# A change to a kernel

A Trainium2 kernel in Tile. Each change is traced through the code before it is run; then its result is given, and at the end why.

## The inputs

From the reference program:

~~~python
D_MODEL = 2048
BATCH = 1
SEQ = 1024
DEPTH = 1
GRID_W = 64
CTX_LEN = 256
N_MIXERS = 2
N_HEADS = 16
HEAD_DIM = D_MODEL // N_HEADS
NA_MAX_ROWS = 8
NA_COLS = 16
CONV_WIDTH = 3
N_EXPERTS = 16
EC_FACTOR = 2
D_FF_EXPERT = D_MODEL // 2
N_MOD = 6
RMS_EPS = 1e-6
NEG_INF = -1e30
N_CONV_LAYERS = (DEPTH + N_MIXERS - 1) // N_MIXERS
N_NA_LAYERS = DEPTH // N_MIXERS
kernel_name = "hybrid_shortconv_natten_ecmoe_dit"
_drawn_inputs = setup_inputs
def setup_inputs(seed: int = 0) -> dict:
    key = jax.random.key(seed)
    ks = jax.random.split(key, 20)
    D, F, E = D_MODEL, D_FF_EXPERT, N_EXPERTS
    nrm = jax.random.normal
    return {
        'x': nrm(ks[0], (BATCH, SEQ, D), jnp.float32),
        'c': nrm(ks[1], (BATCH, D), jnp.float32),
        'ctx': nrm(ks[2], (BATCH, CTX_LEN, D), jnp.float32),
        'c_ctx': nrm(ks[3], (D,), jnp.float32),
        'w_ada': nrm(ks[4], (DEPTH, D, N_MOD * D), jnp.float32) * (0.5 * D ** -0.5),
        'b_ada': nrm(ks[5], (DEPTH, N_MOD * D), jnp.float32) * 0.01,
        'norm_g': 1.0 + 0.02 * nrm(ks[6], (DEPTH, 2, D), jnp.float32),
        'conv_w_in': nrm(ks[7], (N_CONV_LAYERS, D, 3 * D), jnp.float32) * D ** -0.5,
        'conv_w': nrm(ks[8], (N_CONV_LAYERS, CONV_WIDTH, D), jnp.float32) * CONV_WIDTH ** -0.5,
        'conv_w_out': nrm(ks[9], (N_CONV_LAYERS, D, D), jnp.float32) * D ** -0.5,
        'attn_w_qkv': nrm(ks[10], (N_NA_LAYERS, D, 3 * D), jnp.float32) * D ** -0.5,
        'attn_w_out': nrm(ks[11], (N_NA_LAYERS, D, D), jnp.float32) * D ** -0.5,
        'attn_rpb': 0.1 * nrm(ks[12], (N_NA_LAYERS, N_HEADS, 2 * NA_MAX_ROWS - 1, 2 * NA_COLS - 1), jnp.float32),
        'w_router': nrm(ks[13], (DEPTH, D, E), jnp.float32) * D ** -0.5,
        'w1': nrm(ks[14], (DEPTH, E, D, F), jnp.float32) * D ** -0.5,
        'w3': nrm(ks[15], (DEPTH, E, D, F), jnp.float32) * D ** -0.5,
        'w2': nrm(ks[16], (DEPTH, E, F, D), jnp.float32) * F ** -0.5,
        'final_g': 1.0 + 0.02 * nrm(ks[17], (D,), jnp.float32),
    }
def setup_inputs(seed=0):
    import zlib
    import numpy as np
    out = dict(_drawn_inputs(seed))
    spreads = {}
    factors = {'b_ada': 3.645, 'norm_g': 3.933, 'final_g': 2.823}
    for name, (base, spread) in spreads.items():
        noise = np.random.default_rng([zlib.crc32(name.encode()), seed]).standard_normal(out[name].shape)
        drawn = base * np.exp(spread * noise) if base else spread * noise
        out[name] = __import__('jax').numpy.asarray(drawn.astype(out[name].dtype))
    for name, factor in factors.items():
        out[name] = (out[name] * factor).astype(out[name].dtype)
    return out
~~~

## The kernel

This version passes the check below. Parts that the changes do not touch are left out, as marked.

~~~python
from contextlib import ExitStack
import concourse.bass as bass
import concourse.tile as tile
from concourse import mybir
from concourse._compat import with_exitstack
F32 = mybir.dt.float32
F32R = mybir.dt.float32r
BF16 = mybir.dt.bfloat16
I32 = mybir.dt.int32
AF = mybir.ActivationFunctionType
OP = mybir.AluOpType
AX = mybir.AxisListType
P = 128
N = 1024
D = 2048
E = 16
F = 1024
CAP = 128
NC_ = N // P
KD = D // P
KF = F // P
EPS = 1e-6
NSLOT = 41
def dram(t, offset, *dims):
    return bass.AP(tensor=t.tensor, offset=t.offset + offset, ap=[list(d) for d in dims])
@with_exitstack
def hybrid_layer(ctx: ExitStack, tc: tile.TileContext, x, c, w_ada, b_ada, norm_g, w_in, w_conv, w_out,
                 w_router, w1, w3, w2, final_g, out):
# ... lines 29 to 31 left out
    consts = ctx.enter_context(tc.tile_pool(name="consts", bufs=1))
    slots = ctx.enter_context(tc.tile_pool(name="slots", bufs=NSLOT))
    scratch = ctx.enter_context(tc.tile_pool(name="scratch", bufs=1, space=bass.MemoryType.DRAM))
    psum = ctx.enter_context(tc.tile_pool(name="psum", bufs=2, space=bass.MemoryType.PSUM))
    ctx.enter_context(tc.manual_schedule())
    def slot(dtype=F32, name="s"):
        return slots.tile([P, 1024], dtype, name=name, tag="s")
    def acc_bank():
        return psum.tile([P, 512], F32, name="acc", tag="acc", bufs=6)
    def tr_bank():
        return psum.tile([P, 512], F32, name="tr", tag="tr", bufs=2)
    mm = nc.tensor.matmul
    def v3(t, b=128):
        return t.rearrange("p (a b) -> p a b", b=b)
    def split(raw, hi=None, lo=None):
        hi = slot(F32R, "hi") if hi is None else hi
        lo = slot(F32R, "lo") if lo is None else lo
        nc.scalar.copy(hi, raw)
        nc.vector.tensor_sub(lo, raw, hi.bitcast(F32))
        return hi, lo
    def rsqrt(y, v, t):
        nc.scalar.activation(y, v, AF.Sqrt)
        nc.vector.reciprocal(y, y)
        nc.vector.tensor_mul(t, y, y)
        nc.vector.tensor_mul(t, t, v)
        nc.vector.tensor_scalar(t, t, -0.5, 1.5, op0=OP.mult, op1=OP.add)
        nc.vector.tensor_mul(y, y, t)
    ident = consts.tile([P, P], F32, name="ident")
    iot = consts.tile([P, P], F32, name="iot")
    nc.gpsimd.iota(iot, pattern=[[1, P]], base=0, channel_multiplier=-1, allow_small_or_imprecise_dtypes=True)
    nc.vector.tensor_scalar(ident, iot, 0.0, None, op0=OP.is_equal)
    before = consts.tile([P, P], BF16, name="before")
    nc.vector.tensor_scalar(before, iot, 0.0, None, op0=OP.is_gt)
    ones_b = consts.tile([P, P], BF16, name="ones_b")
    nc.vector.memset(ones_b, 1.0)
    ones = consts.tile([P, 1], F32, name="ones")
    nc.vector.memset(ones, 1.0)
    slot_ids = iot
# ... lines 70 to 92 stand in the diff
    S1 = consts.tile([P, KD], F32, name="S1")
    G2 = consts.tile([P, KD], F32, name="G2")
    S2 = consts.tile([P, KD], F32, name="S2")
    def w4(name):
        return wp.tile([P, 1024], F32, name=name, tag="w4", bufs=6)
    ada1_acc, ada1_raw = {}, {}
    def load_ada1(i):
# ... lines 100 to 110 stand in the diff
            nc.sync.dma_start(v3(t, 256), dram(w_ada, q * 4 * P * 6 * D + m * D + g * 256,
                                               [6 * D, P], [P * 6 * D, 4], [1, 256]))
            ada1_raw[i].append(t)
    def load_win(h):
        n, half = divmod(h, 2)
        j, part = divmod(n, 3)
        col = (2, 1, 0)[part] * D + j * P
        t = slot(name="wraw")
        nc.sync.dma_start(v3(t), dram(w_in, half * 8 * P * 3 * D + col, [3 * D, P], [P * 3 * D, 8], [1, P]))
        return t
# ... lines 121 to 135 stand in the diff
        whl[h] = split(raws.pop(h))
    def conv_in_mm(banks, h, k8, first, last):
        whi, wlo = whl[h]
        k = (h % 2) * 8 + k8
        ws, wl = whi[:, k8 * P:(k8 + 1) * P], wlo[:, k8 * P:(k8 + 1) * P]
        for i, (w, hh) in enumerate(((ws, hhi[k]), (ws, hlo[k]), (wl, hhi[k]))):
# ... lines 142 to 200 stand in the diff
    ada_raw, ada_acc = {}, {}
    def ada_load(i):
        if i >= len(ada_loads):
            return
        u, kk = ada_loads[i]
        m, q = ada_units[u]
        col = m * D + q * 512
        if kk == 0:
            a = wp.tile([P, 512], F32, name="ada_acc")
            nc.gpsimd.memset(a, 0.0)
            nc.gpsimd.dma_start(a[0:1], dram(b_ada, col, [512, 1], [1, 512]))
            ada_acc[u] = a
        t = w4("ada_raw").rearrange("p (a b) -> p a b", b=512)
        nc.sync.dma_start(t, dram(w_ada, kk * 2 * P * 6 * D + col, [6 * D, P], [P * 6 * D, 2], [1, 512]))
        ada_raw[i] = t
    def ada_use(i):
        if i < 0 or i >= len(ada_loads):
            return
        u, kk = ada_loads[i]
        m, q = ada_units[u]
        t, a = ada_raw.pop(i), ada_acc[u]
        for r in range(2):
            k = 2 * kk + r
            nc.vector.scalar_tensor_tensor(a, t[:, r], silu_c[:, k:k + 1], a, op0=OP.mult, op1=OP.add)
        if kk < 7:
            return
        ps = tr_bank()
        if m in (2, 5):
            mm(ps[0:1], ones, a, start=True, stop=True)
            row = a[0:1]
            nc.scalar.copy(row, ps[0:1])
            nc.gpsimd.dma_start(mods[(m == 5):(m == 5) + 1, q * 512:(q + 1) * 512], row)
        else:
            for i in range(4):
                mm(ps[:, i:i + 1], a[:, i * P:(i + 1) * P], ones, start=True, stop=True)
            s = slice(4 * q, 4 * q + 4)
            if m == 3:
                nc.vector.tensor_copy(S2[:, s], ps[:, :4])
            else:
                nc.vector.scalar_tensor_tensor(G2[:, s], ps[:, :4], 1.0, ng2[:, s], op0=OP.add, op1=OP.mult)
    zd = scratch.tile([KD, P, N], F32, name="zd")
    conv = {}
    def evac(n):
        j, part = divmod(n, 3)
        bk = banks.pop(n)
        if part == 0:
            u = w4("u")
            for b in range(2):
                nc.scalar.copy(u[:, b * 512:(b + 1) * 512], bk[b])
            conv[j] = u
        elif part == 1:
            u = conv[j]
            for b in range(2):
                s = slice(b * 512, (b + 1) * 512)
                nc.vector.tensor_mul(u[:, s], bk[b], u[:, s])
            t = w4("cv")
            nc.vector.tensor_scalar(t, u, wc(1, j), None, op0=OP.mult)
            nc.vector.scalar_tensor_tensor(t[:, 1:], u[:, :N - 1], wc(0, j), t[:, 1:], op0=OP.mult, op1=OP.add)
            nc.vector.scalar_tensor_tensor(t[:, :N - 1], u[:, 1:], wc(2, j), t[:, :N - 1], op0=OP.mult, op1=OP.add)
# ... lines 260 to 269 left out
        raws[h] = load_win(h)
# ... lines 271 to 279 left out
    def wo_load():
# ... lines 281 to 283 left out
        pt, q, kp = wo_seq[i]
# ... lines 285 to 288 left out
    def wo_split():
# ... lines 290 to 292 left out
        wo[wo_seq[i]] = split(wraw.pop(i))
        wo_n[1] += 1
    def z_load(pt, kp):
        t = slot(name="zraw")
        nc.sync.dma_start(v3(t, 512),
                          zd[2 * kp:2 * kp + 2, :, pt * 512:(pt + 1) * 512].rearrange("k p t -> p k t"))
        zraw[pt, kp] = t
    def z_split(pt, kp):
        zhl[pt, kp] = split(zraw.pop((pt, kp)))
    def x_load(pt, q):
        xq_t[pt, q] = []
        for i in range(2):
            t = slot(name="xq")
            nc.sync.dma_start(v3(t, 512), dram(x, (pt * 4 + 2 * i) * P * D + q * 512, [D, P], [P * D, 2], [1, 512]))
            xq_t[pt, q].append(t)
    pre = []
    for kp in range(7):
        pre.append((lambda kp=kp: z_load(0, kp)))
        if kp:
            pre.append((lambda kp=kp: z_split(0, kp - 1)))
        if kp in (1, 2, 3, 4):
            pre.append(wo_load)
        if kp in (4, 5):
            pre.append(wo_split)
    pre.append(lambda: z_split(0, 6))
    pre.append(lambda: x_load(0, 0))
# ... lines 319 to 322 left out
    for h in range(6, NH):
        n, half = divmod(h, 2)
        if h + LA < NH:
            raws[h + LA] = load_win(h + LA)
        for _ in range(2):
# ... lines 328 to 330 left out
        if h + 2 < NH:
            win_split(h + 2)
        if half == 0:
            banks[n] = [acc_bank(), acc_bank()]
        for k8 in range(8):
            conv_in_mm(banks[n], h, k8, half == 0 and k8 == 0, half == 1 and k8 == 7)
            if h >= LAST:
                for _ in range(2):
                    if pre:
                        pre.pop(0)()
        whl.pop(h)
        if half:
            evac(n)
    while pre:
        pre.pop(0)()
    z_load(0, 7)
    work.close()
# ... lines 348 to 354 stand in the diff
    for k in range(KD):
        mm(ps[:, :E], S2[:, k:k + 1].to_broadcast([P, P]), wr[:, k], start=k == 0, stop=k == KD - 1)
    rbias = consts.tile([P, E], F32, name="rbias")
    nc.vector.tensor_copy(rbias, ps[:, :E])
    g1b = big.tile([P, D], F32, name="g1b", bufs=1)
    nc.gpsimd.dma_start(g1b, mods[0:1].to_broadcast([P, D]))
    x1d = scratch.tile([N, D], F32, name="x1d")
    accd = scratch.tile([N, D], F32, name="accd")
    def out_mm(bank, ch, q, k):
        pt, i = divmod(ch, 4)
        zh, zl = zhl[pt, k // 2]
        wh, wl = wo[pt, q, k // 2]
        zs = slice((k % 2) * 512 + i * P, (k % 2) * 512 + (i + 1) * P)
        ws = slice((k % 2) * 512, (k % 2 + 1) * 512)
        mm(bank, zh[:, zs], wh[:, ws], start=k == 0, stop=False)
        mm(bank, zh[:, zs], wl[:, ws], start=False, stop=False)
        mm(bank, zl[:, zs], wh[:, ws], start=False, stop=k == KD - 1)
    ss2 = consts.tile([P, NC_, 4], F32, name="ss2")
    r2 = consts.tile([P, NC_], F32, name="r2")
    aff = consts.tile([P, NC_, E], F32, name="aff")
    lg = consts.tile([P, E], F32, name="lg")
    sm = consts.tile([P, 4], F32, name="sm")
    lbank = {}
    def xblock(ch, q):
        pt, i = divmod(ch, 4)
        return xq_t[pt, q][i // 2][:, (i % 2) * 512:(i % 2 + 1) * 512]
    def out_evac(bank, ch, q):
        t = big.tile([P, 512], F32, name="tmp")
        nc.vector.tensor_mul(t, bank, g1b[:, q * 512:(q + 1) * 512])
        xq = xblock(ch, q)
        nc.vector.tensor_add(xq, t, xq)
        nc.scalar.activation(t, xq, AF.Square, accum_out=ss2[:, ch, q:q + 1])
    def x1_store(pt, q):
        for i in range(2):
            for dst in (x1d, accd):
                r0 = (pt * 4 + 2 * i) * P
                nc.gpsimd.dma_start(dst[r0:r0 + 2 * P, q * 512:(q + 1) * 512].rearrange("(c p) d -> p c d", p=P),
                                    v3(xq_t[pt, q][i], 512))
# ... lines 393 to 412 stand in the diff
        nc.vector.tensor_reduce(sm[:, 0:1], ss2[:, ch], axis=AX.X, op=OP.add)
        nc.vector.tensor_scalar(sm[:, 0:1], sm[:, 0:1], 1.0 / D, EPS, op0=OP.mult, op1=OP.add)
        rsqrt(r, sm[:, 0:1], sm[:, 1:2])
        nc.vector.scalar_tensor_tensor(lg, lbank[pt][:, i0 * E:(i0 + 1) * E], r, rbias, op0=OP.mult, op1=OP.add)
        nc.vector.tensor_reduce(sm[:, 2:3], lg, axis=AX.X, op=OP.max)
        nc.vector.tensor_scalar(lg, lg, sm[:, 2:3], None, op0=OP.subtract)
        nc.scalar.activation(lg, lg, AF.Exp, accum_out=sm[:, 3:4])
        nc.vector.reciprocal(sm[:, 3:4], sm[:, 3:4])
        nc.vector.tensor_scalar(aff[:, ch], lg, sm[:, 3:4], None, op0=OP.mult)
    def wo_ready(key):
        while key not in wo:
            wo_load()
            wo_split()
    todo = []
    pt1 = []
    for pt in range(2):
        for q in range(4):
            if q < 3:
                x_load(pt, q + 1)
            elif pt == 0:
                x_load(1, 0)
            if pt == 1 and q == 3:
                break
            bk = [acc_bank() for _ in range(4)]
            for k in range(KD):
                if k % 2 == 0:
                    if pt == 0 and q == 0 and k == 14:
                        z_split(0, 7)
                    wo_ready((pt, q, k // 2))
                    wo_load()
# ... lines 443 to 450 stand in the diff
                        zhl.pop((0, k // 2))
                        z_load(1, k // 2)
                        if k > 1:
                            z_split(1, k // 2 - 1)
            if pt == 0 and q == 3:
                z_split(1, 7)
            if pt == 1 and q == 0:
                for i in range(4):
                    softmax(i)
            for i in range(4):
                out_evac(bk[i], 4 * pt + i, q)
# ... lines 462 to 474 stand in the diff
    def c_load():
# ... lines 476 to 482 stand in the diff
        nload[0] += 1
    def c_split():
# ... lines 485 to 491 stand in the diff
        if c0 == 0:
            rows_e[e] = slot(name="arow")
        for b in range(c0 // 4, (c1 + 3) // 4):
            lo, hi = max(c0, 4 * b), min(c1, 4 * b + 4)
            ps = tr_bank()
            for ch in range(lo, hi):
                nc.tensor.transpose(ps[:, (ch - 4 * b) * P:(ch - 4 * b + 1) * P],
                                    aff[:, ch, e:e + 1].to_broadcast([P, P]), ident)
            nc.scalar.copy(rows_e[e][:, lo * P:hi * P], ps[:, (lo - 4 * b) * P:(hi - 4 * b) * P])
    def rank_part(e, src, t0, t1):
        if e not in rank_ps:
            rank_ps[e] = acc_bank()
            rank_n[e] = 0
        ps, row = rank_ps[e], rows_e[e]
        a = aff[:, src, e:e + 1]
        g = mp.tile([P, N + P], BF16, name="cmp")
        m = min(max(src + 1, t0), t1)
        if m > t0:
            nc.vector.tensor_scalar(g[:, t0 * P:m * P], row[:, t0 * P:m * P], a, None, op0=OP.is_lt)
        if t1 > m:
            nc.vector.tensor_scalar(g[:, m * P:t1 * P], row[:, m * P:t1 * P], a, None, op0=OP.is_le)
        own = t0 <= src < t1
        if own:
            nc.vector.scalar_tensor_tensor(g[:, N:], row[:, src * P:(src + 1) * P], a, before,
                                           op0=OP.is_equal, op1=OP.mult)
        todo_mm = [(t, g[:, t * P:(t + 1) * P]) for t in range(t0, t1)]
        if own:
            todo_mm.append((src, g[:, N:]))
        def count():
            for t, w in todo_mm:
                mm(ps[:, t:t + 1], w, ones_b[:, :1], start=rank_n[e] == 0, stop=True, skip_group_check=True)
                rank_n[e] += 1
        rank_todo.append(count)
    rank_todo = []
    def rank_flush():
        while rank_todo:
            rank_todo.pop(0)()
    K = 20
    for i in range(4):
        ch = 4 + i
        bank = acc_bank()
        for k in range(KD):
            if i == 0 and k % 2 == 0:
                wo_ready((1, 3, k // 2))
# ... lines 536 to 544 stand in the diff
            if i == 3 and k >= 6:
                rank_flush()
                if k - 6 < 7:
                    rank_part(0, k - 6, 0, 7)
            if i == 3 and k % 2 == 1:
                wo.pop((1, 3, k // 2))
                zhl.pop((1, k // 2))
                for _ in range(3):
                    if nload[0] < K:
                        c_load()
# ... lines 555 to 561 stand in the diff
    aux = consts.tile([P, NC_, E, 3], F32, name="aux")
    tok = consts.tile([P, NC_], F32, name="tok")
    nc.gpsimd.iota(tok, pattern=[[P, NC_]], base=0, channel_multiplier=1, allow_small_or_imprecise_dtypes=True)
# ... lines 565 to 583 stand in the diff
        return fin.tile([P, D], F32, name="rowsbuf", bufs=2)
    def gather(e):
        idx = info[e][1]
        g = rowsbuf()
        nc.gpsimd.indirect_dma_start(out=g, out_offset=None, in_=x1d[:, :],
                                     in_offset=bass.IndirectOffsetOnAxis(ap=idx[:, :1], axis=0))
        xg[e] = g
# ... lines 591 to 614 stand in the diff
    for c_ in range(7):
        rank_part(0, c_, 7, 8)
        rank_flush()
    select(0)
    p2.close()
    fin = ctx.enter_context(tc.tile_pool(name="fin", bufs=1))
    g2b = fin.tile([P, D], F32, name="g2b")
# ... lines 622 to 704 stand in the diff
    import numpy as np
    import concourse.bacc as bacc
    from concourse.bass_utils import run_bass_kernel_spmd
    nc = bacc.Bacc("TRN2", target_bir_lowering=False, num_devices=1)
    arrays, args = {}, []
    for name in _INS:
        a = np.ascontiguousarray(inputs[name])
        arrays[name] = a
        args.append(nc.dram_tensor(name, a.shape, mybir.dt.from_np(a.dtype), kind="ExternalInput").ap())
    o = nc.dram_tensor("out", (1, N, D), F32, kind="ExternalOutput").ap()
    with tile.TileContext(nc) as tc:
        hybrid_layer(tc, *args, o)
    r = run_bass_kernel_spmd(nc, [arrays], core_ids=[0])
    return r.results[0]["out"]
~~~

## The check

Each version is built for the chip and then run in the instruction-level simulator with its race detector on. The run must end, and the outputs must be finite and agree with the reference within bounds. A version can fail by a data race, a semaphore race, a deadlock, NaN or inf, wrong values, a read of memory that it has not written, or a refusal by the build. The simulator fills memory that was never written with NaN and refuses most reads of bytes that still belong to an earlier tile. Tile gives a tile its slot at its first write; tiles of one tag take their slots in the order in which the code first writes them, while other ready work may be reordered; a deadlock over slots is found when the kernel is built.

## Change 1, to the kernel above

~~~diff
--- before.py
+++ after.py
@@ -70,23 +70,28 @@
     nc.gpsimd.iota(slot_ids, pattern=[[1, P]], base=0, channel_multiplier=0, allow_small_or_imprecise_dtypes=True)
     work = ctx.enter_context(ExitStack())
     wp = work.enter_context(tc.tile_pool(name="work", bufs=2))
-    rows = slot(name="rows")[:96, :P]
+    rows = slot(name="rows")[:, :P]
     nc.scalar.dma_start(rows[0:16], dram(c, 0, [P, 16], [1, P]))
     nc.scalar.dma_start(rows[16:48], dram(norm_g, 0, [P, 32], [1, P]))
     nc.scalar.dma_start(rows[48:96], dram(w_conv, 0, [P, 48], [1, P]))
+    nc.scalar.dma_start(rows[96:128], dram(b_ada, 0, [P, 32], [1, P]))
     xcol = []
     for j in range(KD):
         t = slot(name="xcol")
         nc.sync.dma_start(v3(t), dram(x, j * P, [D, P], [P * D, NC_], [1, P]))
         xcol.append(t)
     wr = consts.tile([P, KD, E], F32, name="wr")
+    nc.scalar.dma_start(wr, dram(w_router, 0, [E, P], [P * E, KD], [1, E]))
     ps = tr_bank()
-    nc.tensor.transpose(ps[:, :96], rows, ident[:96, :96])
-    cols = consts.tile([P, 96], F32, name="cols")
-    nc.vector.tensor_copy(cols, ps[:, :96])
+    nc.tensor.transpose(ps[:, :P], rows, ident)
+    cols = consts.tile([P, P], F32, name="cols")
+    nc.vector.tensor_copy(cols, ps[:, :P])
     silu_c = consts.tile([P, KD], F32, name="silu_c")
     nc.scalar.activation(silu_c, cols[:, 0:16], AF.Silu)
     ng1, ng2 = cols[:, 16:32], cols[:, 32:48]
+    ba1 = cols[:, 96:112]
+    nc.vector.tensor_scalar(cols[:, 112:128], cols[:, 112:128], 1.0, None, op0=OP.add)
+    ba2 = cols[:, 112:128]
     def wc(i, j):
         return cols[:, 48 + 16 * i + j:49 + 16 * i + j]
     G1 = consts.tile([P, KD], F32, name="G1")
@@ -100,11 +105,6 @@
         if i >= 32:
             return
         g, q = divmod(i, 4)
-        if q == 0:
-            acc = wp.tile([P, 2, 256], F32, name="ada_acc")
-            nc.gpsimd.memset(acc, 0.0)
-            nc.gpsimd.dma_start(acc[0:1], dram(b_ada, g * 256, [2 * D, 1], [D, 2], [1, 256]))
-            ada1_acc[g] = acc
         ada1_raw[i] = []
         for m in range(2):
             t = w4("wa")
@@ -121,15 +121,35 @@
     for i in range(3):
         load_ada1(i)
     ss = consts.tile([P, KD, NC_], F32, name="ss")
+    xT_t = []
     for j in range(KD):
+        t = slot(name="xT")
+        for b in range(2):
+            ps = tr_bank()
+            for i in range(4):
+                nc.tensor.transpose(ps[:, i * P:(i + 1) * P], xcol[j][:, (4 * b + i) * P:(4 * b + i + 1) * P], ident)
+            nc.scalar.copy(t[:, b * 512:(b + 1) * 512], ps)
+        xT_t.append(t)
         sq = slot(name="sq")
-        nc.scalar.activation(sq, xcol[j], AF.Square)
+        if j % 3 == 2:
+            nc.scalar.activation(sq, xcol[j], AF.Square)
+        else:
+            nc.gpsimd.tensor_tensor(sq, xcol[j], xcol[j], op=OP.mult)
         nc.vector.tensor_reduce(ss[:, j], v3(sq), axis=AX.X, op=OP.add)
-    st = consts.tile([P, 4, NC_], F32, name="st")
-    rstd = consts.tile([P, NC_], F32, name="rstd")
+        xcol[j] = None
+    st = consts.tile([P, 3, NC_], F32, name="st")
     nc.vector.tensor_reduce(st[:, 0], ss.rearrange("p j c -> p c j"), axis=AX.X, op=OP.add)
     nc.vector.tensor_scalar(st[:, 1], st[:, 0], 1.0 / D, EPS, op0=OP.mult, op1=OP.add)
-    rsqrt(rstd, st[:, 1], st[:, 2])
+    rsqrt(st[:, 0], st[:, 1], st[:, 2])
+    rrow = slot(name="rrow")
+    for b in range(2):
+        ps = tr_bank()
+        for i in range(4):
+            nc.tensor.transpose(ps[:, i * P:(i + 1) * P],
+                                st[:, 0, 4 * b + i:4 * b + i + 1].to_broadcast([P, P]), ident)
+        nc.scalar.copy(rrow[:, b * 512:(b + 1) * 512], ps)
+    for j in range(KD):
+        nc.gpsimd.tensor_tensor(xT_t[j], xT_t[j], rrow, op=OP.mult)
     raws, whl = {}, {}
     hhi, hlo = [None] * KD, [None] * KD
     def win_split(h):
@@ -142,59 +162,79 @@
             for b in range(2):
                 mm(banks[b], w, hh[:, b * 512:(b + 1) * 512], start=first and i == 0, stop=last and i == 2)
     banks = {n: [acc_bank(), acc_bank()] for n in range(3)}
-    hw = {}
-    def conv_group(g):
-        half = g // 4
+    def conv_k(k):
         for n in range(3):
-            for k8 in (2 * (g % 4), 2 * (g % 4) + 1):
-                conv_in_mm(banks[n], 2 * n + half, k8, g == 0 and k8 == 0, g == 7 and k8 == 7)
+            conv_in_mm(banks[n], 2 * n + k // 8, k % 8, k == 0, k == KD - 1)
+    def ada1_dve(i):
+        g, q = divmod(i, 4)
+        acc = ada1_acc[g]
+        for kk in range(3):
+            k = 4 * q + kk
+            for m in range(2):
+                w = v3(ada1_raw[i][m], 256)[:, kk]
+                if k == 0:
+                    nc.vector.tensor_scalar(acc[:, m], w, silu_c[:, k:k + 1], None, op0=OP.mult)
+                else:
+                    nc.vector.scalar_tensor_tensor(acc[:, m], w, silu_c[:, k:k + 1], acc[:, m],
+                                                   op0=OP.mult, op1=OP.add)
+    ada1_ps = {}
+    def ada1_pe(i):
+        g, q = divmod(i, 4)
+        if q == 0:
+            ada1_ps[g] = tr_bank()
+        ps = ada1_ps[g]
+        k = 4 * q + 3
+        for m in range(2):
+            w = v3(ada1_raw[i][m], 256)[:, 3]
+            for b in range(2):
+                mm(ps[:, 2 * m + b:2 * m + b + 1], w[:, b * P:(b + 1) * P], silu_c[:, k:k + 1],
+                   start=q == 0 and m == 0 and b == 0, stop=False, skip_group_check=True)
+    def hT(j):
+        th = slot(name="hT")
+        hi, lo = slot(F32R, "hi"), slot(F32R, "lo")
+        nc.scalar.activation(hi, xT_t[j], AF.Identity, bias=S1[:, j:j + 1], scale=G1[:, j:j + 1])
+        nc.scalar.activation(th, xT_t[j], AF.Identity, bias=S1[:, j:j + 1], scale=G1[:, j:j + 1])
+        xT_t[j] = None
+        hhi[j], hlo[j] = hi, lo
+        return lambda: nc.vector.tensor_sub(lo, th, hi.bitcast(F32))
+    for n in range(3):
+        raws[2 * n] = load_win(2 * n)
+    lo_todo = []
     for g in range(8):
-        if g == 0:
-            for n in range(3):
-                raws[2 * n] = load_win(2 * n)
-        acc = ada1_acc.pop(g)
+        ada1_acc[g] = wp.tile([P, 2, 256], F32, name="ada_acc")
         for q in range(4):
-            ts = ada1_raw.pop(4 * g + q)
-            for kk in range(4):
-                k = 4 * q + kk
-                for m in range(2):
-                    nc.vector.scalar_tensor_tensor(acc[:, m], v3(ts[m], 256)[:, kk], silu_c[:, k:k + 1], acc[:, m],
-                                                   op0=OP.mult, op1=OP.add)
-            load_ada1(4 * g + q + 3)
-        ps = tr_bank()
+            i = 4 * g + q
+            ada1_dve(i)
+            ada1_pe(i)
+            load_ada1(i + 3)
+            if lo_todo and q < 2:
+                lo_todo.pop(0)()
+            if g == 1 and q == 0:
+                for n in range(3):
+                    win_split(2 * n)
+            if g == 5 and q == 0:
+                for n in range(3):
+                    win_split(2 * n + 1)
+            if g and q in (1, 2):
+                conv_k(2 * (g - 1) + q - 1)
+                if 2 * (g - 1) + q - 1 == 7:
+                    for n in range(3):
+                        whl.pop(2 * n)
+                        raws[2 * n + 1] = load_win(2 * n + 1)
+        acc, ps = ada1_acc.pop(g), ada1_ps.pop(g)
         for m in range(2):
-            for i in range(2):
-                mm(ps[:, 2 * m + i:2 * m + i + 1], acc[:, m, i * P:(i + 1) * P], ones, start=True, stop=True)
+            for b in range(2):
+                mm(ps[:, 2 * m + b:2 * m + b + 1], acc[:, m, b * P:(b + 1) * P], ones, start=False, stop=True,
+                   skip_group_check=True)
         d2 = slice(2 * g, 2 * g + 2)
-        nc.vector.scalar_tensor_tensor(G1[:, d2], ps[:, 2:4], 1.0, ng1[:, d2], op0=OP.add, op1=OP.mult)
-        nc.vector.tensor_copy(S1[:, d2], ps[:, 0:2])
-        for j in (2 * g, 2 * g + 1):
-            xs = slot(name="xs")
-            nc.gpsimd.tensor_tensor(v3(xs), v3(xcol[j]), rstd[:, :, None].to_broadcast([P, NC_, P]), op=OP.mult)
-            t = xs
-            for b in range(2):
-                ps = tr_bank()
-                for i in range(4):
-                    nc.tensor.transpose(ps[:, i * P:(i + 1) * P], xs[:, (4 * b + i) * P:(4 * b + i + 1) * P], ident)
-                hw[b] = ps
-            th = slot(name="hT")
-            for b in range(2):
-                nc.scalar.activation(th[:, b * 512:(b + 1) * 512], hw[b], AF.Identity,
-                                     bias=S1[:, j:j + 1], scale=G1[:, j:j + 1])
-            hhi[j], hlo[j] = split(th)
-        if g == 0:
-            for n in range(3):
-                win_split(2 * n)
-        if g:
-            conv_group(g - 1)
-        if g == 3:
-            for n in range(3):
-                raws[2 * n + 1] = load_win(2 * n + 1)
-        if g == 4:
-            for n in range(3):
-                whl.pop(2 * n)
-                win_split(2 * n + 1)
-    conv_group(7)
+        nc.vector.tensor_add(S1[:, d2], ps[:, 0:2], ba1[:, d2])
+        nc.vector.tensor_add(G1[:, d2], ps[:, 2:4], ba2[:, d2])
+        nc.vector.tensor_mul(G1[:, d2], G1[:, d2], ng1[:, d2])
+        lo_todo += [hT(2 * g), hT(2 * g + 1)]
+    for f in lo_todo:
+        f()
+    conv_k(14)
+    conv_k(15)
     mods = scratch.tile([2, D], F32, name="mods")
     ada_units = [(m, q) for m in (2, 3, 4, 5) for q in range(4)]
     ada_loads = [(u, kk) for u in range(len(ada_units)) for kk in range(8)]
@@ -348,7 +388,6 @@
     mp = ctx.enter_context(tc.tile_pool(name="moe", bufs=2))
     p2 = ctx.enter_context(ExitStack())
     big = p2.enter_context(tc.tile_pool(name="big", bufs=2))
-    nc.scalar.dma_start(wr, dram(w_router, 0, [E, P], [P * E, KD], [1, E]))
     wrp = consts.tile([P, KD, E], F32, name="wrp")
     nc.vector.tensor_tensor(wrp, wr, G2[:, :, None].to_broadcast([P, KD, E]), op=OP.mult)
     ps = tr_bank()
@@ -393,20 +432,29 @@
     def x1_store_one(ch, q):
         for dst in (x1d, accd):
             nc.gpsimd.dma_start(dst[ch * P:(ch + 1) * P, q * 512:(q + 1) * 512], xblock(ch, q))
-    def out_router(ch, q):
-        pt, i0 = divmod(ch, 4)
+    def out_transpose(ch, q):
         xq = xblock(ch, q)
         ps = tr_bank()
         for i in range(4):
             nc.tensor.transpose(ps[:, i * P:(i + 1) * P], xq[:, i * P:(i + 1) * P], ident)
         xT = big.tile([P, 512], F32, name="x1T")
         nc.scalar.copy(xT, ps)
+        return xT
+    def out_logits(ch, q, xT):
+        pt, i0 = divmod(ch, 4)
         if pt not in lbank:
             lbank[pt] = acc_bank()
         for i in range(4):
             k = 4 * q + i
             mm(lbank[pt][:, i0 * E:(i0 + 1) * E], xT[:, i * P:(i + 1) * P], wrp[:, k],
                start=ch % 4 == 0 and k == 0, stop=k == KD - 1, skip_group_check=True)
+    log_todo = []
+    def router_step():
+        if log_todo:
+            out_logits(*log_todo.pop(0))
+        if todo:
+            t = todo.pop(0)
+            log_todo.append((*t, out_transpose(*t)))
     def softmax(ch):
         pt, i0 = divmod(ch, 4)
         r = r2[:, ch:ch + 1]
@@ -443,8 +491,8 @@
                     wo_split()
                 for i in range(4):
                     out_mm(bk[i], 4 * pt + i, q, k)
-                if todo and k % 3 == 2:
-                    out_router(*todo.pop(0))
+                if k % 3 == 2:
+                    router_step()
                 if k % 2 == 1:
                     wo.pop((pt, q, k // 2))
                     if pt == 0 and q == 3:
@@ -462,13 +510,22 @@
                 todo.append((4 * pt + i, q))
             x1_store(pt, q)
     chunks = []
-    for e in range(E):
+    def up_chunks(e):
         for k in range(KD):
-            chunks.append((w1, e * D * F + k * P * F, F))
-            chunks.append((w3, e * D * F + k * P * F, F))
+            chunks.append((w1, e * D * F + k * P * F, F, k in NAT))
+            chunks.append((w3, e * D * F + k * P * F, F, k in NAT))
+    def down_chunks(e):
         for hf in range(2):
             for k in range(KF):
-                chunks.append((w2, e * F * D + k * P * D + hf * 1024, D))
+                chunks.append((w2, e * F * D + k * P * D + hf * 1024, D, False))
+    NAT = (1, 3, 5, 7)
+    up_chunks(0)
+    for e in range(1, E):
+        up_chunks(e)
+        down_chunks(e - 1)
+    down_chunks(E - 1)
+    def is_nat(i):
+        return chunks[i][3]
     craw, chl = {}, {}
     nload = [0]
     nsplit = [0]
@@ -476,7 +533,7 @@
         i = nload[0]
         if i >= len(chunks):
             return
-        src, off, stride = chunks[i]
+        src, off, stride, _ = chunks[i]
         t = slot(name="craw")
         nc.sync.dma_start(t, dram(src, off, [stride, P], [1, 1024]))
         craw[i] = t
@@ -485,7 +542,8 @@
         i = nsplit[0]
         if i >= len(chunks):
             return
-        chl[i] = split(craw.pop(i))
+        if not is_nat(i):
+            chl[i] = split(craw.pop(i))
         nsplit[0] += 1
     rows_e, rank_ps, rank_n = {}, {}, {}
     def rank_rows(e, c0, c1):
@@ -536,9 +594,9 @@
                 wo_load()
                 wo_split()
             out_mm(bank, ch, 3, k)
-            if todo and k % 3 == 2:
-                out_router(*todo.pop(0))
-                if i and not todo:
+            if k in (2, 3, 5, 8, 11) if i == 0 else k in (2, 4):
+                router_step()
+                if i and k == 4:
                     softmax(ch - 1)
             if i == 3 and k == 5:
                 rank_rows(0, 0, 7)
@@ -555,7 +613,8 @@
         out_evac(bank, ch, 3)
         x1_store_one(ch, 3)
         todo.append((ch, 3))
-    out_router(*todo.pop(0))
+    router_step()
+    router_step()
     softmax(7)
     while nload[0] < K:
         c_load()
@@ -565,19 +624,20 @@
     nc.gpsimd.tensor_copy(aux[:, :, :, 0], tok[:, :, None].to_broadcast([P, NC_, E]))
     nc.gpsimd.tensor_copy(aux[:, :, :, 1], aff)
     nc.gpsimd.tensor_copy(aux[:, :, :, 2], r2[:, :, None].to_broadcast([P, NC_, E]))
-    info, xg, xT = {}, {}, {}
+    info, xg, oh_t = {}, {}, {}
     def select(e):
         pos = mp.tile([P, NC_], F32, name="pos")
         nc.vector.tensor_copy(pos, rank_ps.pop(e)[:, :NC_])
         oh = slot(name="oh")
+        oh_t[e] = oh
         nc.vector.tensor_tensor(v3(oh), slot_ids[:, None, :].to_broadcast([P, NC_, P]),
                                 pos[:, :, None].to_broadcast([P, NC_, P]), op=OP.is_equal)
         ps = tr_bank()
         for k in range(NC_):
             mm(ps[:, :3], oh[:, k * P:(k + 1) * P], aux[:, k, e], start=k == 0, stop=k == NC_ - 1)
-        inf = mp.tile([P, 4], F32, name="inf")
+        inf = mp.tile([P, 4], F32, name="inf", bufs=4)
         nc.vector.tensor_copy(inf[:, :3], ps[:, :3])
-        idx = mp.tile([P, 1], I32, name="idx")
+        idx = mp.tile([P, 1], I32, name="idx", bufs=4)
         nc.vector.tensor_copy(idx, inf[:, 0:1])
         info[e] = (inf, idx)
     def rowsbuf():
@@ -591,24 +651,95 @@
     def gathered(e):
         g = xg[e]
         nc.vector.tensor_scalar(g, g, info[e][0][:, 2:3], None, op0=OP.mult)
-    def xe_half(e, hf):
+    xe = {}
+    def xe_part(e, b):
+        if b == 0:
+            xe[e] = [[slot(name="xe"), slot(F32R, "hi"), slot(F32R, "lo")] for _ in range(2)]
+        t, hi, lo = xe[e][b // 2]
         g = xg[e]
-        t = slot(name="xe")
-        for b in range(2):
-            ps = tr_bank()
-            for i in range(4):
-                k = 8 * hf + 4 * b + i
-                nc.tensor.transpose(ps[:, i * P:(i + 1) * P], g[:, k * P:(k + 1) * P], ident)
-            for i in range(4):
-                k = 8 * hf + 4 * b + i
-                nc.scalar.activation(t[:, (4 * b + i) * P:(4 * b + i + 1) * P], ps[:, i * P:(i + 1) * P],
-                                     AF.Identity, bias=S2[:, k:k + 1], scale=G2[:, k:k + 1])
-        xT.setdefault(e, []).append(split(t))
-    def use_chunk(i, banks, sh, sl, first, last):
+        ps = tr_bank()
+        for i in range(4):
+            k = 4 * b + i
+            nc.tensor.transpose(ps[:, i * P:(i + 1) * P], g[:, k * P:(k + 1) * P], ident)
+        for i in range(4):
+            k = 4 * b + i
+            s = slice((k % 8) * P, (k % 8 + 1) * P)
+            nc.scalar.activation(t[:, s], ps[:, i * P:(i + 1) * P], AF.Identity, bias=S2[:, k:k + 1],
+                                 scale=G2[:, k:k + 1])
+        s = slice((b % 2) * 512, (b % 2 + 1) * 512)
+        split(t[:, s], hi[:, s], lo[:, s])
+    def use_chunk(i, banks, sf, sh, sl, first, last):
+        if is_nat(i):
+            w = craw.pop(i)
+            for b in range(2):
+                mm(banks[b], sf, w[:, b * 512:(b + 1) * 512], start=first, stop=last)
+            return
         wh, wl = chl.pop(i)
         for w, a, f, l in ((wh, sh, first, False), (wl, sh, False, False), (wh, sl, False, last)):
             for b in range(2):
                 mm(banks[b], a, w[:, b * 512:(b + 1) * 512], start=f, stop=l)
+    hmid, hT2 = {}, {}
+    def gate_up(e, ab, ub):
+        hm = slot(name="hm")
+        for b in range(2):
+            s = slice(b * 512, (b + 1) * 512)
+            nc.scalar.activation(hm[:, s], ab[b], AF.Silu)
+            nc.vector.tensor_mul(hm[:, s], ub[b], hm[:, s])
+        hmid[e] = hm
+    def hid_part(e, b):
+        if b == 0:
+            hT2[e] = (slot(F32R, "hh"), slot(F32R, "hl"))
+        hh, hl = hT2[e]
+        hm = hmid[e]
+        ps = tr_bank()
+        for i in range(4):
+            nc.tensor.transpose(ps[:, i * P:(i + 1) * P], hm[:, (4 * b + i) * P:(4 * b + i + 1) * P], ident)
+        s = slice(b * 512, (b + 1) * 512)
+        nc.scalar.copy(hh[:, s], ps)
+        nc.vector.tensor_sub(hl[:, s], ps, hh[:, s].bitcast(F32))
+    step = [0]
+    SL = 3
+    def next_chunk():
+        i = step[0]
+        step[0] += 1
+        while nsplit[0] <= min(i + SL, len(chunks) - 1):
+            c_split()
+        if nload[0] - i < K:
+            c_load()
+        return i
+    def seg_up(e, hooks):
+        ab = [acc_bank() for _ in range(2)]
+        ub = [acc_bank() for _ in range(2)]
+        for k in range(KD):
+            t, xh, xl = xe[e][k // 8]
+            s = slice((k % 8) * P, (k % 8 + 1) * P)
+            for bk in (ab, ub):
+                use_chunk(next_chunk(), bk, t[:, s], xh[:, s], xl[:, s], k == 0, k == KD - 1)
+            for f in hooks.get(k, ()):
+                f()
+        xe.pop(e)
+        gate_up(e, ab, ub)
+    def seg_down(e, hooks, emit):
+        hh, hl = hT2[e]
+        for hf in range(2):
+            yb = [acc_bank() for _ in range(2)]
+            for k in range(KF):
+                s = slice(k * P, (k + 1) * P)
+                use_chunk(next_chunk(), yb, None, hh[:, s], hl[:, s], k == 0, k == KF - 1)
+                for f in hooks.get(8 * hf + k, ()):
+                    f()
+            emit(hf, yb)
+        hT2.pop(e)
+    def y_evac(e, y, hf, yb):
+        for b in range(2):
+            s = slice(hf * 1024 + b * 512, hf * 1024 + (b + 1) * 512)
+            nc.vector.scalar_tensor_tensor(y[:, s], yb[b], info[e][0][:, 1:2], g2b[:, s], op0=OP.mult, op1=OP.mult)
+    def down_scatter(e, hooks):
+        y = rowsbuf()
+        seg_down(e, hooks, lambda hf, yb: y_evac(e, y, hf, yb))
+        nc.gpsimd.indirect_dma_start(out=accd[:, :],
+                                     out_offset=bass.IndirectOffsetOnAxis(ap=info[e][1][:, :1], axis=0),
+                                     in_=y, in_offset=None, compute_op=OP.add)
     rank_rows(0, 7, 8)
     rank_part(0, 7, 0, 8)
     rank_flush()
@@ -622,83 +753,91 @@
     gather(0)
     nc.gpsimd.dma_start(g2b, mods[1:2].to_broadcast([P, D]))
     gathered(0)
+    for b in range(4):
+        xe_part(0, b)
+    def up_hooks(e):
+        h = {k: [] for k in range(KD)}
+        if e < E:
+            h[0].append(lambda: rank_rows(e, 0, NC_))
+            for k in range(NC_ + 1):
+                h[k].append(rank_flush)
+                if k < NC_:
+                    h[k].append(lambda k=k: rank_part(e, k, 0, NC_))
+            h[9] += [lambda: select(e), lambda: gather(e)]
+            h[14].append(lambda: gathered(e))
+        return h
+    h = up_hooks(1)
+    seg_up(0, h)
+    for b in range(4):
+        xe_part(1, b)
+    h = up_hooks(2)
+    h[2].append(lambda: hid_part(0, 0))
+    h[3].append(lambda: hid_part(0, 1))
+    seg_up(1, h)
+    for e in range(E - 2):
+        h = {k: [] for k in range(16)}
+        h[3].append(lambda: hid_part(e + 1, 0))
+        h[4].append(lambda: hid_part(e + 1, 1))
+        for b in range(4):
+            h[7 + 2 * b].append(lambda b=b: xe_part(e + 2, b))
+        down_scatter(e, h)
+        seg_up(e + 2, up_hooks(e + 3))
+    L = E - 1
+    oht = slot(F32R, "oht")
+    h = {k: [] for k in range(16)}
+    h[3].append(lambda: hid_part(L, 0))
+    h[4].append(lambda: hid_part(L, 1))
+    def oht_part(b):
+        ps = tr_bank()
+        for i in range(4):
+            nc.tensor.transpose(ps[:, i * P:(i + 1) * P], oh_t[L][:, (4 * b + i) * P:(4 * b + i + 1) * P], ident)
+        nc.scalar.copy(oht[:, b * 512:(b + 1) * 512], ps)
+    h[6].append(lambda: oht_part(0))
+    h[7].append(lambda: oht_part(1))
+    down_scatter(L - 1, h)
+    fg = [slot(name="fg") for _ in range(2)]
     for hf in range(2):
-        xe_half(0, hf)
-    c_split()
-    c_split()
-    step = [0]
-    def next_chunk():
-        c_load()
-        c_split()
-        i = step[0]
-        step[0] += 1
-        return i
-    for e in range(E):
-        ab = [acc_bank() for _ in range(2)]
-        ub = [acc_bank() for _ in range(2)]
-        for k in range(KD):
-            xh, xl = xT[e][k // 8]
-            s = slice((k % 8) * P, (k % 8 + 1) * P)
-            for bk in (ab, ub):
-                use_chunk(next_chunk(), bk, xh[:, s], xl[:, s], k == 0, k == KD - 1)
-            if e + 1 < E:
-                if k == 0:
-                    rank_rows(e + 1, 0, NC_)
-                rank_flush()
-                if k < NC_:
-                    rank_part(e + 1, k, 0, NC_)
-                if k == 8:
-                    select(e + 1)
-                    gather(e + 1)
-                if k == 14:
-                    gathered(e + 1)
-        xT.pop(e)
-        hm = slot(name="hm")
+        nc.scalar.dma_start(fg[hf], dram(final_g, hf * 1024, [0, P], [1, 1024]))
+    res = {}
+    def res_load(ch):
+        res[ch] = [slot(name="fin") for _ in range(2)]
+        for hf in range(2):
+            nc.sync.dma_start(res[ch][hf], accd[ch * P:(ch + 1) * P, hf * 1024:(hf + 1) * 1024])
+    sf = consts.tile([P, NC_, 8], F32, name="sf")
+    y = rowsbuf()
+    yhl = {}
+    def combine(ch, hf):
+        yh, yl = yhl[hf]
+        o = oht[:, ch * P:(ch + 1) * P]
+        bk = [acc_bank() for _ in range(2)]
         for b in range(2):
             s = slice(b * 512, (b + 1) * 512)
-            nc.scalar.activation(hm[:, s], ab[b], AF.Silu)
-            nc.vector.tensor_mul(hm[:, s], ub[b], hm[:, s])
-        if e + 1 < E:
-            for hf in range(2):
-                xe_half(e + 1, hf)
-        hh, hl = slot(F32R, "hh"), slot(F32R, "hl")
+            mm(bk[b], o, yh[:, s], start=True, stop=False)
+            mm(bk[b], o, yl[:, s], start=False, stop=True)
+        t = res[ch][hf]
         for b in range(2):
-            ps = tr_bank()
-            for i in range(4):
-                nc.tensor.transpose(ps[:, i * P:(i + 1) * P], hm[:, (4 * b + i) * P:(4 * b + i + 1) * P], ident)
             s = slice(b * 512, (b + 1) * 512)
-            nc.scalar.copy(hh[:, s], ps)
-            nc.vector.tensor_sub(hl[:, s], ps, hh[:, s].bitcast(F32))
-        y = rowsbuf()
-        inf, idx = info.pop(e)
-        for hf in range(2):
-            yb = [acc_bank() for _ in range(2)]
-            for k in range(KF):
-                s = slice(k * P, (k + 1) * P)
-                use_chunk(next_chunk(), yb, hh[:, s], hl[:, s], k == 0, k == KF - 1)
-            for b in range(2):
-                s = slice(hf * 1024 + b * 512, hf * 1024 + (b + 1) * 512)
-                nc.vector.scalar_tensor_tensor(y[:, s], yb[b], inf[:, 1:2], g2b[:, s], op0=OP.mult, op1=OP.mult)
-        nc.gpsimd.indirect_dma_start(out=accd[:, :], out_offset=bass.IndirectOffsetOnAxis(ap=idx[:, :1], axis=0),
-                                     in_=y, in_offset=None, compute_op=OP.add)
-    fg = [slot(name="fg") for _ in range(2)]
-    for hf in range(2):
-        nc.sync.dma_start(fg[hf], dram(final_g, hf * 1024, [0, P], [1, 1024]))
-    sf = consts.tile([P, 4 * NC_], F32, name="sf")
+            nc.vector.tensor_add(t[:, s], bk[b], t[:, s])
+        sq = slot(name="sq")
+        nc.scalar.activation(sq, t, AF.Square, accum_out=sf[:, ch, hf:hf + 1])
+    def last_emit(hf, yb):
+        y_evac(L, y, hf, yb)
+        yhl[hf] = split(y[:, hf * 1024:(hf + 1) * 1024])
+    h = {k: [] for k in range(16)}
     for ch in range(NC_):
-        t = [slot(name="fin") for _ in range(2)]
-        f = sf[:, 4 * ch:4 * ch + 4]
-        for hf in range(2):
-            nc.sync.dma_start(t[hf], accd[ch * P:(ch + 1) * P, hf * 1024:(hf + 1) * 1024])
-        sq = slot(name="sq")
-        for hf in range(2):
-            nc.scalar.activation(sq, t[hf], AF.Square, accum_out=f[:, hf:hf + 1])
+        h[ch].append(lambda ch=ch: res_load(ch))
+        h[8 + ch].append(lambda ch=ch: combine(ch, 0))
+    seg_down(L, h, last_emit)
+    for ch in range(NC_):
+        combine(ch, 1)
+        f = sf[:, ch]
         nc.vector.tensor_add(f[:, 2:3], f[:, 0:1], f[:, 1:2])
         nc.vector.tensor_scalar(f[:, 2:3], f[:, 2:3], 1.0 / D, EPS, op0=OP.mult, op1=OP.add)
-        rsqrt(f[:, 3:4], f[:, 2:3], f[:, 0:1])
+        rsqrt(f[:, 3:4], f[:, 2:3], f[:, 4:5])
         for hf in range(2):
-            nc.vector.scalar_tensor_tensor(t[hf], t[hf], f[:, 3:4], fg[hf], op0=OP.mult, op1=OP.mult)
-            nc.scalar.dma_start(out[ch * P:(ch + 1) * P, hf * 1024:(hf + 1) * 1024], t[hf])
+            t = res[ch][hf]
+            nc.vector.scalar_tensor_tensor(t, t, f[:, 3:4], fg[hf], op0=OP.mult, op1=OP.mult)
+            nc.sync.dma_start(out[ch * P:(ch + 1) * P, hf * 1024:(hf + 1) * 1024], t)
 _INS = ["x", "c", "w_ada", "b_ada", "norm_g", "conv_w_in", "conv_w", "conv_w_out", "w_router", "w1", "w3", "w2",
         "final_g"]
 def kernel(**inputs):
~~~

### Trace

1. The hunks, in order.
- a. `rows` grows to 128 partitions, `b_ada` goes into `rows[96:128]`; the `wr` load moves up; `cols` is [P,128]; `ba1`, `ba2` are new.
- b. `load_ada1` loses the `acc` allocation, memset and bias DMA.
- c. x is transposed first into 16 `xT` slots (tag `tr`, tag `s`); `rrow` holds rstd as a row; GpSimd squares and scales.
- d. The ada1 sum is split between `ada1_dve` (kk 0..2) and `ada1_pe` (kk 3, one `tr` bank per g); `load_ada1(i + 3)` no longer follows a pop; `conv_k`, `hT`, `lo_todo`.
- e. The router splits into `out_transpose` and `out_logits` through `log_todo`.
- f. Chunk order changes; NAT chunks stay fp32; `inf`/`idx` get bufs=4; `xe_part`, `hid_part`, `seg_up`, `seg_down`.
- g. The last expert is combined through `oht`, with `res`, `sf` [P,8,8] and a new tail.

2. Hunk a. `b_ada` offset 0, 32 rows of 128 = 4096 values: shift (rows 96..111) and scale (112..127). After the transpose `cols[p, 96+j] = b_ada[j*128+p]`, the layout of `S1[:, j]`. All 128 partitions of `rows` are written by four DMAs before the transpose. G1 = (ps + b + 1)·ng1 equals the old formula.

3. Slot count at the start. `rows` + 16 `xcol` + per j one `xT` and one `sq`. `xcol[j]`'s last reader is the square at trip j, so the peak is near 1+16+2. Later: 16 `xT` turning into 32 hi/lo, plus `whl` 6 and `raws` 3. At g=5, q=0: hi/lo for j 0..9 = 20, `xT` 10..15 = 6, `th` up to 2, raws 3, new splits 6 = 37 of 41. At the end of g=7: hi/lo 32, `whl` 6, and transients `xT`14,15 and `th`: hi14, th14 (xT14 freed), hi15, th15 (xT15 freed), lo14, lo15. Start 28+2+6 = 36; peak 36+2−1+2 = 39. Under 41.

4. `ada1_pe` accumulation. `start=q == 0 and m == 0 and b == 0` is set once per bank. The Trainium skill, "PSUM — Partial Sum Buffer", states that a first matmul clears the bits of the whole bank, and later groups in disjoint columns then overwrite. Columns 0..3 are disjoint: q=0 overwrites all four, q=1..3 add, the four `ones` matmuls add. k coverage: DVE takes 0,1,2,4,5,6,…,14, PE takes 3,7,11,15; all 16. `acc[:, m]` is first written at k=0 by `tensor_scalar`, so the removed memset is covered. No `tr_bank()` is called between `ada1_ps[g]` and its reads, and two live tiles never share a bank, so no foreign start clears it.

5. `w4` pressure: bufs=6, two tiles per i, three loads ahead. `load_ada1(i+3)` is written after both readers of i; six tiles stay live, as the tag allows. The dict keeps stale handles, but `ada1_raw[i]` is not read after trip i.

6. `conv_k` order. g=1: q=0 runs lo0 and `win_split(0,2,4)`; q=1 runs lo1 then `conv_k(0)`; q=2 `conv_k(1)`. g=4, q=2: k=7, pops even h, loads odd h; g=5, q=0 splits them; q=1 runs `conv_k(8)` with h=2n+1, k8=0, k=8. g=7 gives 12, 13; lo14, lo15 precede `conv_k(14)`, `conv_k(15)`. Each `hlo[k]` is written before use; start at k=0, stop at k=15.

7. Norm. `rsqrt(st[:,0], st[:,1], st[:,2])` overwrites the sum after `st[:,1]` is formed. `rrow[p, ch*128+t]` = rstd of token t of chunk ch, matching `xT` columns (4b+i)·128.

8. Router timing. `k % 3 == 2` gives five steps (2,5,8,11,14) for four todo entries: T0; L0,T1; L1,T2; L2,T3; L3. So during (1,0) the logits for (0..3, q=3) finish before `softmax(0..3)`. In the tail, i=0 steps at 2,3,5,8,11 clear (4..7, q=2). For i≥1: k=2 transposes (ch−1, 3), k=4 finishes it, then `softmax(ch-1)`; at i=3 `softmax(6)` precedes `rank_rows(0,0,7)` at k=5. Two closing steps serve ch 7. `x1T` has at most 1 live plus 1 new, within bufs=2.

9. Chunk order. Produced: up0, up1, down0, up2, down1, …, up15, down14, down15. Consumed: `seg_up(0)`, `seg_up(1)`, then down e, up e+2 for e=0..13, down14, down15. They agree. `next_chunk` splits up to i+3; loads stay K=20 ahead (i=0: 20−0<20 false; i=1: loads one). NAT chunks skip the split and are popped from `craw`; fp32 × fp32 with `t[:, s]`, and k=0, 15 are not NAT, so start and stop stay on the split path.

10. Closures. `h[3].append(lambda: hid_part(e + 1, 0))` runs inside the same trip of e, so late binding holds the right value. `up_hooks(16)` is empty by `if e < E`.

11. `acc` banks (6). In `seg_up`: ab, ub = 4, `rank_ps` = 1, freed by `select` at k=9. `yb` needs two: one or two are free, the rest follow `gate_up`. In the last `seg_down` hf=1: yb 2 plus `combine` 2.

12. `rowsbuf` (2). g(e+2) is gathered in `seg_up(e+1)`, y(e) first written at the end of hf=0 of down e; g(e+2)'s last read is hook 13. g(e+3) is written in `seg_up(e+2)` after the scatter of y(e) is issued. Two live at most. `info`: at select(e+3), e+1, e+2, e+3 are needed and e by its scatter: 4 = bufs.

13. Slots in the MoE phase. Chunks in flight: about 20 loaded, with up to 4 split adding one each, about 24. Plus `xe` 6, `hh/hl` 2, `hm` 1, `arow` 1, `oh` 1: about 35; the next `xe` is built only after `seg_up` freed the last. In the tail no chunks remain to load: at most 16 chunks +4, `oht`, `hh/hl`, `fg` 2, and `res` grows by 2 per k while chunks fall by one. At k=7: 8 chunks + 4 + 16 + 1 + 2 + 2 = 33; `yhl[0]` 2, `sq` 1: 36. It fits. `oh_t[15]` stays live until `oht_part(1)`.

14. Last expert. `oh` is [token, slot] per chunk; its transpose `oht` [slot, token] is lhsT, `yh` [slot, d] the rhs; 0/1 values are exact under F32R. `res_load` reads `accd` after the scatter of expert 14 in trace order; both name the pool tile `accd`, so the read-after-write edge is drawn. `yhl[0]` is set by `last_emit(0)` before hook 8; `sf` columns 0,1 are written before column 2. The final store indexes `out[ch*P:…]` as before.

15. Weighing. No certain fault shows in the printed lines. The riskiest points are the slot budget near 39 of 41 in step 3, with lines 260–279 left out, and the shared bank in `ada1_pe`, closed by its single `start=q == 0 and m == 0 and b == 0`. The forecast is a pass, with a slot deadlock as the next most likely result.

Verdict before the run: it passes the check (chance of passing: 66 in 100).

### Result

The version passed the check.

## Why change 1 passed

A near version deadlocked:

~~~text
DeadlockException: Deadlock detected!
Tile inf_11014 (needed by I-11015, InstTensorCopy from kernel.py::639) is waiting for a slot of tag 'inf' (without tag= or offset=, a tile's tag is its name) of pool 'moe' (bufs=2); all of that tag's slots are held by inf_10095, inf_10480.
If the tiles on a line above must be live at the same time, raise bufs= for their tag or give some of them another tag.
  line 854, in kernel: with tile.TileContext(nc) as tc:
~~~

From that version to this one:

~~~diff
--- before.py
+++ after.py
@@ -636,7 +636,7 @@
         for k in range(NC_):
             mm(ps[:, :3], oh[:, k * P:(k + 1) * P], aux[:, k, e], start=k == 0, stop=k == NC_ - 1)
-        inf = mp.tile([P, 4], F32, name="inf")
+        inf = mp.tile([P, 4], F32, name="inf", bufs=4)
         nc.vector.tensor_copy(inf[:, :3], ps[:, :3])
-        idx = mp.tile([P, 1], I32, name="idx")
+        idx = mp.tile([P, 1], I32, name="idx", bufs=4)
         nc.vector.tensor_copy(idx, inf[:, 0:1])
         info[e] = (inf, idx)
~~~

The reordered expert loop runs `select` well ahead of the down projection, so `inf` and `idx` live much longer than before. `select(0)` runs before the loop, `up_hooks(1)` fires `select(1)` inside `seg_up(0, h)`, and `up_hooks(2)` fires `select(2)` inside `seg_up(1, h)`. Only then does `down_scatter(0, h)` reach `y_evac`, which reads `info[e][0][:, 1:2]` for expert 0. Three `inf` tiles are live there.

The message states the rule: a tile waits for a slot of its tag, and `bufs=` must cover the tiles of that tag live at once, or some of them need another tag. In the near version tag 'inf' had the `moe` pool's `bufs=2`. The waiting copy I-11015 is likely that of `select(2)`, and the holders inf_10095 and inf_10480 are likely experts 0 and 1. The reader that frees expert 0's tile is a VectorE instruction written after that copy, and it writes `y`, a `rowsbuf` tile first written only after the `g` of `gather(2)`, which needs the `idx` copied from the waiting `inf`, so the wait never ends. Tile found this while building, so there was no program.

`inf = mp.tile([P, 4], F32, name="inf", bufs=4)` closes it. `idx` has the same shape of life, ending at the scatter that reads `info[e][1][:, :1]`; two slots for `idx` alone were not run. The kernel before the change held only experts e and e+1 at once, so two slots sufficed there.

The trace in hindsight. Step 12 decided it by setting the live `info` tiles against `bufs=4`. Its count is high for `inf`: at `select(e+3)` only e+1, e+2 and e+3 hold one, three; expert e holds only `idx`, until its scatter ends.

Step 13, "At k=7: 8 chunks + 4" is false for the chunks: `next_chunk` has split up to i+3 = 10, so chunks 8..10 take 6 slots and 11..15 take 5, which is 11. The sum is 32, not 33, and 35, not 36, with `yhl[0]` and `sq`. The same step's "`hh/hl` 2" is low inside `down_scatter(e, h)`: `hid_part(e + 1, 0)` and `hid_part(e + 1, 1)` write the next pair while `hT2[e]` is still read, so two pairs, 4 slots, are live there.

Step 3 rested on the left-out lines 260 to 279 and step 14 on Tile's edge through `accd`. The build settles the slot budget and the simulator run settles the shared bank of step 4 and the `accd` order; a chip run was not made.

To carry over. When a change moves a producer such as `select` several trips ahead of its last reader, count for each small tag how many tiles are written before the first is last read, and compare that with the `bufs` the tag really has, the pool's default included.
